# A change to a kernel

A Trainium2 kernel in raw Bass for eight cores. Each change is traced through the code before it is run; then its result is given, and at the end why.

## The inputs

From the reference program:

~~~python
D_MODEL = 1024
BATCH = 1
SEQ = 1024
DEPTH = 1
CHUNK = 64
EPS = 1e-6
A_WIDTH = 512
CONV_WIDTH_A = 3
N_HEADS = 8
N_KV_HEADS = 2
HEAD_DIM = 64
WINDOW = 128
WINDOW_CHUNKS = WINDOW // CHUNK
SGU_LEN = 128
SGU_GROUPS = 4
SGU_WIDTH = 512
SGU_GROUP_DIM = SGU_WIDTH // SGU_GROUPS
N_BRANCH = 3
BRANCH_WIDTH = 512
D_FF = 2816
CONV_WIDTH_F = 3
SPLIT_SIZES = (A_WIDTH, A_WIDTH, A_WIDTH,
               N_HEADS * HEAD_DIM, N_KV_HEADS * HEAD_DIM, N_KV_HEADS * HEAD_DIM,
               SGU_WIDTH, SGU_WIDTH,
               N_BRANCH * D_MODEL)
D_IN = sum(SPLIT_SIZES)
SPLIT_POINTS = [int(c) for c in np.cumsum(SPLIT_SIZES)[:-1]]
kernel_name = 'hybrid_gated_conv_swa_sgu_convffn'
_drawn_inputs = setup_inputs
def setup_inputs(seed: int = 0) -> dict:
    key = jax.random.key(seed)
    ks = jax.random.split(key, 17)
    f32 = jnp.float32
    nrm = lambda k, shape, scale: jax.random.normal(k, shape, f32) * scale
    return {
        'x': nrm(ks[0], (BATCH, SEQ, D_MODEL), 1.0),
        'mix_norm_g': 1.0 + nrm(ks[1], (DEPTH, D_MODEL), 0.02),
        'w_in': nrm(ks[2], (DEPTH, D_MODEL, D_IN), D_MODEL ** -0.5),
        'b_in': nrm(ks[3], (DEPTH, D_IN), 0.02),
        'conv_a_w': nrm(ks[4], (DEPTH, CONV_WIDTH_A, A_WIDTH), CONV_WIDTH_A ** -0.5),
        'q_norm_g': 1.0 + nrm(ks[5], (DEPTH, HEAD_DIM), 0.02),
        'k_norm_g': 1.0 + nrm(ks[6], (DEPTH, HEAD_DIM), 0.02),
        'attn_sink': nrm(ks[7], (DEPTH, N_HEADS), 0.5),
        'sgu_norm_g': 1.0 + nrm(ks[8], (DEPTH, SGU_WIDTH), 0.02),
        'sgu_w': nrm(ks[9], (DEPTH, SGU_GROUPS, SGU_LEN, SGU_LEN), SGU_LEN ** -0.5),
        'sgu_b': 1.0 + nrm(ks[10], (DEPTH, SGU_GROUPS, SGU_LEN), 0.02),
        'w_branch': nrm(ks[11], (DEPTH, N_BRANCH, BRANCH_WIDTH, D_MODEL), BRANCH_WIDTH ** -0.5),
        'w_out': nrm(ks[12], (DEPTH, D_MODEL, D_MODEL), D_MODEL ** -0.5),
        'ffn_norm_g': 1.0 + nrm(ks[13], (DEPTH, D_MODEL), 0.02),
        'w_up': nrm(ks[14], (DEPTH, D_MODEL, 2 * D_FF), D_MODEL ** -0.5),
        'conv_f_w': nrm(ks[15], (DEPTH, CONV_WIDTH_F, 2 * D_FF), CONV_WIDTH_F ** -0.5),
        'w_down': nrm(ks[16], (DEPTH, D_FF, D_MODEL), D_FF ** -0.5),
    }
def setup_inputs(seed=0):
    import zlib
    import numpy as np
    out = dict(_drawn_inputs(seed))
    spreads = {}
    factors = {'q_norm_g': 8.0,
     'k_norm_g': 8.0,
     'attn_sink': 8.0,
     'sgu_norm_g': 8.0,
     'sgu_b': 8.0,
     'ffn_norm_g': 4.257}
    for name, (base, spread) in spreads.items():
        noise = np.random.default_rng([zlib.crc32(name.encode()), seed]).standard_normal(out[name].shape)
        drawn = base * np.exp(spread * noise) if base else spread * noise
        out[name] = __import__('jax').numpy.asarray(drawn.astype(out[name].dtype))
    for name, factor in factors.items():
        out[name] = (out[name] * factor).astype(out[name].dtype)
    return out
~~~

## The kernel

This version passes the check below. Parts that the changes do not touch are left out, as marked.

~~~python
from contextlib import ExitStack
import concourse.bass as bass
from concourse import mybir
F32 = mybir.dt.float32
F32R = mybir.dt.float32r
ALU = mybir.AluOpType
ACT = mybir.ActivationFunctionType
AX_X = mybir.AxisListType.X
CORES = 8
P = 128
SEQ = 1024
D = 1024
KD = D // P
BR = 512
KB = BR // P
OWN = SEQ // CORES
FRAME = 2 * OWN
HALO = 2
W = HALO + OWN
WA = 2 * HALO + OWN
T2 = FRAME - W
HD = 64
CHUNK = 64
SG = 4
SVV = BR + P
FF_TILES = 22
EPS = 1e-6
TILES = 10
BLOCK = KD * P
RING = 8
SPLIT = 3
EARLY_DOWN = (9, 11, 13)
C_MIX, C_FFN, C_BIAS = 0, 8, 16
N_BIAS = 45
C_CONVF = C_BIAS + N_BIAS
C_CONVA = C_CONVF + 2 * FF_TILES * 3
C_QG = C_CONVA + KB * 3
C_KG, C_SGU, C_SINK, C_MASK = C_QG + 1, C_QG + 2, C_QG + 6, C_QG + 16
C_HEADS = C_QG + 17
C_IDENT = C_HEADS + P
N_CONST = C_IDENT + P
Z_K, Z_Q, Z_U, Z_A, Z_GA, Z_GC, Z_GB, Z_OUT, Z_UP = 0, 1, 5, 9, 21, 37, 53, 69, 77
Z_END = Z_UP + 2 * FF_TILES
BIAS_OF = {Z_K: 0, Z_Q: 1, Z_U: 5, Z_GC: 9, Z_A: 17, Z_GA: 29, Z_GB: 37}
ACT_READS = list(range(Z_U, Z_A)) + list(range(Z_A, Z_GA, 3)) + list(range(Z_GA, Z_OUT, 2))
DVE_READS = [z for z in range(Z_END) if z not in ACT_READS]
DOWN_UNITS = FF_TILES // 2
SVV_UNITS = 3
STREAM = [("kq", i) for i in range(3)] + [("u", i) for i in range(2)] + [("a", i) for i in range(6)]
STREAM += [("svv", i) for i in range(SVV_UNITS)]
for _stage in ("ga", "gc", "gb"):
    STREAM += [(_stage, i) for i in range(KD)]
STREAM += [("out", i) for i in range(KD // 2)]
for _r in range(FF_TILES):
    STREAM += [("up", _r)]
    if _r in EARLY_DOWN:
        STREAM += [("down", EARLY_DOWN.index(_r))]
STREAM += [("down", i) for i in range(SPLIT, DOWN_UNITS)]
POOL_SPLITS = [0] + [SVV_UNITS + i for i in range(SPLIT)]
UNIT = {name: n for n, name in enumerate(STREAM)}
def unit_of(z):
    for z0, stage in ((Z_UP, "up"), (Z_OUT, "out"), (Z_GB, "gb"), (Z_GC, "gc"), (Z_GA, "ga"), (Z_A, "a"), (Z_U, "u"),
                      (Z_K, "kq")):
        if z >= z0:
            return UNIT[stage, (z - z0) // 2], (z - z0) % 2 * BLOCK
LAST_Z = {unit_of(z)[0]: z for z in range(Z_END)}
class Count:
    def __init__(self):
        self.n = 0
    def up(self):
        self.n += 1
        return self.n
def hybrid_layer(nc, x, w_kq, w_svv, w_u, w_gc, w_a, w_ga, w_gb, w_out, w_up, w_down, const, rows, sgu_wt,
                 alibi, out):
    with ExitStack() as ctx:
        def sb(name, shape, dt=F32):
            return ctx.enter_context(nc.sbuf_tensor(name, shape, dt))
        def sem(name):
            return ctx.enter_context(nc.semaphore(name))
        ring = sb("ring", [P, RING, 2 * BLOCK])
        split_hi = sb("split_hi", [P, SPLIT * 2 * BLOCK], F32R)
        split_lo = sb("split_lo", [P, SPLIT * 2 * BLOCK], F32R)
        const_sb = sb("const_sb", [P, N_CONST])
        rows_sb = sb("rows_sb", [P, SVV + SG * W])
        sgu_wt_sb = sb("sgu_wt_sb", [P, SG, P])
        ones = sb("ones", [P, P])
        eps = sb("eps", [P, 1])
        power = sb("power", [P, 1])
        xt = sb("xt", [P, KD, FRAME])
        rms_x = sb("rms_x", [P, FRAME])
        rs_x = sb("rs_x", [P, FRAME])
        h = sb("h", [P, KD, FRAME])
        k_own = sb("k_own", [P, 2, FRAME])
        q_main = sb("q_main", [P, 2, 4, CHUNK])
        q_halo = sb("q_halo", [P, P])
# ... lines 96 to 110 left out
        x1 = sb("x1", [P, KD, W])
# ... lines 112 to 115 left out
        h_hi = parts_hi[:, 0:KD * FRAME].rearrange("p (k t) -> p k t", k=KD)
        h_lo = parts_lo[:, 0:KD * FRAME].rearrange("p (k t) -> p k t", k=KD)
        act_hi = parts_hi[:, :].rearrange("p (k t) -> p k t", k=FF_TILES)
        act_lo = parts_lo[:, :].rearrange("p (k t) -> p k t", k=FF_TILES)
        probs = sb("probs", [P, TILES * P])
        x1_sq = h[:, :, 0:W]
        xg = ring[:, RING - 1, :].rearrange("p (k t) -> p k t", k=KD)
        a_c, a_ch = (t[:, :, :].rearrange("p k t -> p (k t)")[:, 0:KB * WA].rearrange("p (j t) -> p j t", j=KB)
                     for t in (merged, x1))
        scratch = sb("scratch", [P, 4 * FRAME + 4 * 4 * W])
        place = [0]
        def short(n):
            place[0] += n
            assert place[0] <= scratch.shape[1]
            return scratch[:, place[0] - n:place[0]]
        x_sq = short(KD * FRAME).rearrange("p (k t) -> p k t", k=KD)
        place[0] = 0
        k_raw, k_sq, rms_k, rs_k = (short(FRAME) for _ in range(4))
        q_raw, q_sq, rms_q, rs_q = (short(4 * W) for _ in range(4))
# ... lines 135 to 143 left out
        psum = ctx.enter_context(nc.psum_tensor("psum", [P, 8, 512], F32))
        def bank(n, width):
            return psum[:, n, 0:width]
# ... lines 147 to 149 left out
        def col(c):
            return const_sb[:, c:c + 1]
        def bias(z0, i):
            return col(C_BIAS + BIAS_OF[z0] + i)
        ident = const_sb[:, C_IDENT:C_IDENT + P]
        head_ones = const_sb[:, C_HEADS:C_HEADS + P]
        unit_in = [sem(f"unit_in{n}") for n in range(RING)]
        x_in = [sem(f"x_in{n}") for n in range(4)]
        const_in = sem("const_in")
        rows_in = sem("rows_in")
        sgu_wt_in = sem("sgu_wt_in")
        alibi_in = sem("alibi_in")
        k_in = sem("k_in")
        heads_in = sem("heads_in")
        out_done = sem("out_done")
        made = sem("made")
        masked = sem("masked")
        x_squared = sem("x_squared")
        x_gained = sem("x_gained")
        x_added = sem("x_added")
        x_summed = sem("x_summed")
        x_rooted = sem("x_rooted")
        x_scale = sem("x_scale")
        h_ready = sem("h_ready")
        h_split = sem("h_split")
        split_hi_done = sem("split_hi_done")
        split_done = sem("split_done")
        pool_split = sem("pool_split")
        z_done = sem("z_done")
        act_read = sem("act_read")
        dve_read = sem("dve_read")
        qk_biased = sem("qk_biased")
        qk_squared = sem("qk_squared")
        qk_summed = sem("qk_summed")
        qk_rooted = sem("qk_rooted")
        k_ready = sem("k_ready")
        q_ready = sem("q_ready")
        sv_done = sem("sv_done")
# ... lines 188 to 223 left out
        def read_of(z):
            return (act_read, ACT_READS.index(z) + 1) if z in ACT_READS else (dve_read, DVE_READS.index(z) + 1)
        def split_index(n):
            stage, i = STREAM[n]
            return i if stage == "svv" else SVV_UNITS + i
        def loaded(n):
            return unit_in[n % RING], 16 * (n // RING + 1)
        def split_wait(i):
            if i in POOL_SPLITS:
                return pool_split, POOL_SPLITS.index(i) + 1
            return split_done, i + 1 - sum(p < i for p in POOL_SPLITS)
        def freed(n):
            return split_wait(split_index(n)) if STREAM[n][0] in ("svv", "down") else (z_done, LAST_Z[n] + 1)
        def unit_width(n):
            return KD * SVV - 2 * 2 * BLOCK if STREAM[n] == ("svv", 2) else 2 * BLOCK
# ... lines 239 to 241 left out
        block = ctx.enter_context(nc.Block())
        @block.sync
        def _(sp):
            pairs = {"kq": w_kq, "u": w_u, "a": w_a, "out": w_out, "up": w_up, "down": w_down}
            gated = {"gc": w_gc, "ga": w_ga, "gb": w_gb}
            def load(n):
                stage, i = STREAM[n]
                if n >= RING:
                    sp.wait_ge(*freed(n - RING))
                if n == RING - 1:
                    sp.wait_ge(z_done, Z_U)
                    sp.wait_ge(h_ready, KD)
                slot = ring[:, n % RING, :]
                if (stage, i) == ("kq", 2):
                    dst, src = slot[:, 0:BLOCK], w_kq[4]
                elif stage == "svv":
                    dst, src = slot[:, 0:unit_width(n)], w_svv[:, i * 2 * BLOCK:i * 2 * BLOCK + unit_width(n)]
                elif stage in gated:
                    dst, src = slot[:, 0:BLOCK + BR], gated[stage][i]
                else:
                    dst = slot.rearrange("p (b n) -> p b n", b=2)
                    src = pairs[stage][2 * i:2 * i + 2].rearrange("b p n -> p b n")
                sp.dma_start(dst, src).then_inc(unit_in[n % RING], 16)
            def load_x(n):
                sp.dma_start(xt[:, 2 * n:2 * n + 2, :], x[:, 2 * n:2 * n + 2, :]).then_inc(x_in[n], 16)
            load_x(0)
            sp.dma_start(const_sb[:, 0:C_HEADS], const[:, 0:C_HEADS]).then_inc(const_in, 16)
            sp.dma_start(ring[:, 0, 0:BLOCK], w_kq[0]).then_inc(k_in, 16)
            for n in range(1, 4):
                load_x(n)
            sp.dma_start(ring[:, 0, BLOCK:2 * BLOCK], w_kq[1]).then_inc(unit_in[0], 16)
            load(1)
            sp.dma_start(const_sb[:, C_HEADS:N_CONST], const[:, C_HEADS:N_CONST]).then_inc(heads_in, 16)
            for n in range(2, len(STREAM)):
                load(n)
                if STREAM[n] == ("svv", SVV_UNITS - 1):
                    sp.dma_start(rows_sb[:, :], rows.to_broadcast([P, SVV + SG * W])).then_inc(rows_in, 16)
                    sp.dma_start(sgu_wt_sb[:, :, :], sgu_wt).then_inc(sgu_wt_in, 16)
                if STREAM[n] == ("ga", 1):
                    sp.dma_start(probs[:, :], alibi).then_inc(alibi_in, 16)
            for half in range(2):
                cols = slice(half * 512, (half + 1) * 512)
                sp.wait_ge(out_ready, half + 1)
                sp.dma_start(out[:, cols], x1_rows[:, cols]).then_inc(out_done, 16)
            sp.wait_ge(out_done, 32)
        @block.gpsimd
        def _(pool):
            pool.memset(ones[:, :], 1.0).then_inc(made, 1)
            pool.memset(eps[:, :], EPS).then_inc(made, 1)
            pool.memset(power[:, :], -0.5).then_inc(made, 1)
            pool.memset(q_halo[:, :], 0.0).then_inc(made, 1)
            pool.wait_ge(made, 4)
            pool.memset(k_own[HD:P, 0, :], 0.0).then_inc(made, 1)
            pool.wait_ge(made, 5)
            pool.memset(k_own[0:HD, 1, :], 0.0).then_inc(made, 1)
            pool.wait_ge(made, 6)
            def split_unit(n):
                part = split_slot(n)
                pool.wait_ge(split_hi_done, split_index(n) + 1)
                pool.tensor_tensor(split_lo[:, part], ring[:, n % RING, :], split_hi[:, part].bitcast(F32),
                                   ALU.subtract).then_inc(pool_split, 1)
                pool.wait_ge(*split_wait(split_index(n)))
            split_unit(UNIT["svv", 0])
            pool.wait_ge(sgu_wt_in, 16)
            pool.memset(sgu_wt_sb[CHUNK:P, :, 0:CHUNK], 0.0).then_inc(masked, 1)
            pool.wait_ge(masked, 1)
            for grp in range(2):
                pool.wait_ge(sv_squared, grp + 1)
                pool.tensor_scalar(meansq[:, grp:grp + 1], sumsq[:, grp:grp + 1], 1.0 / BR, EPS,
                                   ALU.mult, ALU.add).then_inc(sv_mean, 1)
                pool.wait_ge(sv_mean, grp + 1)
                pool.tensor_tensor(rs_sv[:, grp:grp + 1], meansq[:, grp:grp + 1], power[:, :],
                                   ALU.pow).then_inc(sv_scale, 1)
            pool.wait_ge(sv_biased, 4)
            pool.wait_ge(sv_scale, 2)
            pool.tensor_copy(v_mid[0:HD, :], sv[0:HD, 1, BR:SVV]).then_inc(v_ready, 1)
            pool.wait_ge(v_ready, 1)
            pool.tensor_copy(v_mid[HD:P, :], sv[HD:P, 0, BR:SVV]).then_inc(v_ready, 1)
            pool.wait_ge(v_ready, 2)
            for i in range(1, KD):
                pool.wait_ge(x1_squared, i + 1)
                pool.tensor_tensor(x1_sq[:, 0, :], x1_sq[:, 0, :], x1_sq[:, i, :], ALU.add).then_inc(x1_added, 1)
                pool.wait_ge(x1_added, i)
            for d in range(SPLIT):
                split_unit(UNIT["down", d])
        @block.scalar
        def _(act):
            def split_unit(n):
                stage, i = STREAM[n]
                act.wait_ge(*loaded(n))
                if stage == "down" and i >= SPLIT:
                    act.wait_ge(down_used, i - SPLIT + 1)
                elif stage == "down":
                    act.wait_ge(sv_done, 4)
                act.activation(split_hi[:, split_slot(n)], ring[:, n % RING, 0:unit_width(n)],
                               ACT.Copy).then_inc(split_hi_done, 1)
            def read(z, dst, func, c, width=W):
                act.wait_ge(z_done, z + 1)
                act.activation(dst, bank(z % 4, width), func, bias=col(C_BIAS + c)).then_inc(act_read, 1)
            for n in range(4):
                act.wait_ge(x_in[n], 16)
                act.activation(x_sq[:, 2 * n:2 * n + 2, :], xt[:, 2 * n:2 * n + 2, :], ACT.Square).then_inc(x_squared, 1)
            act.wait_ge(made, 2)
            act.wait_ge(x_summed, 1)
            act.activation(rms_x[:, :], bank(5, FRAME), ACT.Sqrt, bias=eps[:, :], scale=1.0 / D).then_inc(x_rooted, 1)
            act.wait_ge(const_in, 16)
            def add_bias(z, rows_of, squares_of):
                act.wait_ge(*read_of(z))
                act.activation(squares_of, rows_of, ACT.Square, bias=col(C_BIAS + z)).then_inc(qk_squared, 1)
                act.activation(rows_of, rows_of, ACT.Identity, bias=col(C_BIAS + z)).then_inc(qk_biased, 1)
            add_bias(Z_K, k_raw, k_sq)
            act.wait_ge(h_ready, KD)
            act.activation(h_hi, h[:, :, :], ACT.Copy).then_inc(h_split, 1)
            for j in range(4):
                add_bias(Z_Q + j, q_raw[:, j * W:(j + 1) * W], q_sq[:, j * W:(j + 1) * W])
            act.wait_ge(qk_summed, 1)
            act.activation(rms_k, bank(4, FRAME), ACT.Sqrt, bias=eps[:, :], scale=1.0 / HD).then_inc(qk_rooted, 1)
            for g in range(SG):
                read(Z_U + g, u[:, g, :], ACT.Gelu_apprx_tanh, BIAS_OF[Z_U] + g)
            for j in range(KB):
                read(Z_A + 3 * j, a_c[:, j, :], ACT.Identity, BIAS_OF[Z_A] + 3 * j, WA)
                if j == 0:
                    act.wait_ge(qk_summed, 2)
                    act.activation(rms_q.rearrange("p (a b) -> p a b", a=2), psum[:, 6:8, 0:2 * W], ACT.Sqrt,
                                   bias=eps[:, :], scale=1.0 / HD).then_inc(qk_rooted, 1)
                if j == KB - 2:
                    for i in range(SVV_UNITS):
                        split_unit(UNIT["svv", i])
            for grp in range(2):
                rows_v = sv[:, grp, 0:BR]
                act.wait_ge(sv_biased, 2 * grp + 2)
# ... lines 373 to 417 left out
        def _(dve):
            n = Count()
            def stepped(instruction):
                instruction.then_inc(dve_step, 1)
                dve.wait_ge(dve_step, n.up())
            def split_unit(m):
                part = split_slot(m)
                dve.wait_ge(split_hi_done, split_index(m) + 1)
                dve.tensor_tensor(split_lo[:, part], ring[:, m % RING, 0:unit_width(m)], split_hi[:, part].bitcast(F32),
                                  ALU.subtract).then_inc(split_done, 1)
            dve.wait_ge(const_in, 16)
            adds = 0
            for c in range(4):
                dve.wait_ge(x_in[c], 16)
                for k in range(2 * c, 2 * c + 2):
                    dve.tensor_scalar(xg[:, k, :], xt[:, k, :], col(C_MIX + k), None, ALU.mult).then_inc(x_gained, 1)
                dve.wait_ge(x_squared, c + 1)
                for k in range(max(2 * c, 1), 2 * c + 2):
                    if adds:
                        dve.wait_ge(x_added, adds)
                    dve.tensor_tensor(x_sq[:, 0, :], x_sq[:, 0, :], x_sq[:, k, :], ALU.add).then_inc(x_added, 1)
                    adds += 1
            dve.tensor_scalar(q_scale[:, :], col(C_QG), HD ** -0.5, None, ALU.mult).then_inc(dve_step, 1)
            n.up()
            dve.wait_ge(x_rooted, 1)
            dve.reciprocal(rs_x[:, :], rms_x[:, :]).then_inc(x_scale, 1)
            dve.wait_ge(x_scale, 1)
            def scale_product(z, dst, width=W):
                dve.wait_ge(z_done, z + 1)
                dve.tensor_tensor(dst, bank(z % 4, width), rs_x[:, FRAME - width:FRAME], ALU.mult).then_inc(dve_read, 1)
            scale_product(Z_K, k_raw, FRAME)
            scale_product(Z_Q, q_raw[:, 0:W])
            dve.wait_ge(x_gained, KD)
            for k in range(KD):
                dve.tensor_tensor(h[:, k, :], xg[:, k, :], rs_x[:, :], ALU.mult).then_inc(h_ready, 1)
            for j in range(1, 4):
                scale_product(Z_Q + j, q_raw[:, j * W:(j + 1) * W])
            dve.wait_ge(h_split, 1)
            dve.wait_ge(h_ready, KD)
            dve.tensor_tensor(h_lo, h[:, :, :], h_hi.bitcast(F32), ALU.subtract).then_inc(h_split, 1)
            dve.wait_ge(qk_rooted, 1)
            stepped(dve.reciprocal(rs_k, rms_k))
            dve.wait_ge(made, 6)
            dve.wait_ge(qk_biased, 1)
            for g in range(2):
                half = slice(g * HD, (g + 1) * HD)
                dve.scalar_tensor_tensor(out=k_own[half, g, :], in0=k_raw[half, :], scalar=const_sb[half, C_KG:C_KG + 1],
                                         in1=rs_k[half, :], op0=ALU.mult, op1=ALU.mult).then_inc(k_ready, 1)
            def norm_q(j):
                dve.wait_ge(qk_rooted, 2)
                dve.wait_ge(qk_biased, 5)
                every = slice(j * W, (j + 1) * W)
                main, halo = slice(j * W + HALO, (j + 1) * W), slice(j * W, j * W + HALO)
                stepped(dve.reciprocal(rs_q[:, every], rms_q[:, every]))
                dve.scalar_tensor_tensor(out=q_main[:, :, j, :], in0=q_raw[:, main].rearrange("p (c t) -> p c t", t=CHUNK),
                                         scalar=q_scale[:, :], in1=rs_q[:, main].rearrange("p (c t) -> p c t", t=CHUNK),
                                         op0=ALU.mult, op1=ALU.mult).then_inc(q_ready, 1)
                dve.scalar_tensor_tensor(out=q_halo[:, j * HALO:(j + 1) * HALO], in0=q_raw[:, halo], scalar=q_scale[:, :],
                                         in1=rs_q[:, halo], op0=ALU.mult, op1=ALU.mult).then_inc(q_ready, 1)
# ... lines 477 to 482 left out
            def branch_a(j):
                z = Z_A + 3 * j
                dve.wait_ge(*read_of(z))
                dve.wait_ge(z_done, z + 2)
                dve.scalar_tensor_tensor(out=a_ch[:, j, :], in0=bank((z + 1) % 4, WA), scalar=bias(Z_A, 3 * j + 1),
                                         in1=a_c[:, j, :], op0=ALU.add, op1=ALU.mult).then_inc(dve_read, 1)
                dve.wait_ge(*read_of(z + 1))
                stepped(dve.tensor_scalar(a_ch[:, j, 0:2 * HALO], a_ch[:, j, 0:2 * HALO], col(C_MASK), None, ALU.mult))
                taps(y_a[:, j, :], a_ch[:, j, :], W, C_CONVA + 3 * j, dve_step)
                dve.wait_ge(dve_step, n.up())
                dve.wait_ge(z_done, z + 3)
                dve.scalar_tensor_tensor(out=y_a[:, j, :], in0=bank((z + 2) % 4, W), scalar=bias(Z_A, 3 * j + 2),
                                         in1=y_a[:, j, :], op0=ALU.add, op1=ALU.mult).then_inc(dve_read, 1)
            for j in range(KB):
                branch_a(j)
                if j in (1, 2):
                    norm_q(j - 1)
                if j == KB - 2:
                    split_unit(UNIT["svv", 1])
                    split_unit(UNIT["svv", 2])
            norm_q(2)
            norm_q(3)
            dve.wait_ge(rows_in, 16)
            for grp in range(2):
                for half in range(2):
                    cols = slice(half * SVV // 2, (half + 1) * SVV // 2)
                    dve.wait_ge(sv_done, 2 * grp + half + 1)
                    dve.tensor_tensor(sv[:, grp, cols], bank(4 + 2 * grp + half, SVV // 2), rows_sb[:, cols],
                                      ALU.add).then_inc(sv_biased, 1)
# ... lines 512 to 587 left out
            for i in range(KD):
                z = Z_OUT + i
                dve.wait_ge(z_done, z + 1)
                dve.tensor_tensor(x1[:, i, :], bank(z % 4, W), xt[:, i, T2:FRAME], ALU.add).then_inc(dve_read, 1)
                dve.wait_ge(*read_of(z))
                dve.tensor_scalar(x1_g[:, i, :], x1[:, i, :], col(C_FFN + i), None, ALU.mult).then_inc(x1_gained, 1)
            dve.wait_ge(x1_rooted, 1)
            stepped(dve.reciprocal(rs_x1[:, :], rms_x1[:, :]))
# ... lines 596 to 619 left out
            for half in range(2):
                cols = slice(half * 512, (half + 1) * 512)
                dve.wait_ge(down_done, half + 1)
                dve.tensor_tensor(x1_rows[:, cols], bank(4 + half, 512), x1_rows[:, cols], ALU.add).then_inc(out_ready, 1)
        @block.tensor
        def _(pe):
            def product(z, moving, width=W, tiles=KD, first=0, ready=None):
                n, at = unit_of(z)
                pe.wait_ge(*((k_in, 16) if z == Z_K else loaded(n)))
                if z >= 4:
                    pe.wait_ge(*read_of(z - 4))
                for k in range(tiles):
                    if ready:
                        pe.wait_ge(*ready(k))
                    mm = pe.matmul(bank(z % 4, width), ring[:, n % RING, at + k * P:at + (k + 1) * P],
                                   moving[:, k, first:first + width], start=k == 0, stop=k == tiles - 1)
                mm.then_inc(z_done, 1)
            def from_h(z, width=W):
                product(z, h, width, first=FRAME - width, ready=lambda k: (h_ready, k + 1))
            def from_xg(z, width=W):
                product(z, xg, width, first=FRAME - width, ready=lambda k: (x_gained, k + 1))
            def sums(dst, of, squares):
                return pe.matmul(dst, of, squares, start=True, stop=True)
            from_xg(Z_K, FRAME)
            pe.wait_ge(made, 1)
            pe.wait_ge(x_added, KD - 1)
            sums(bank(5, FRAME), ones[:, :], x_sq[:, 0, :]).then_inc(x_summed, 1)
            for j in range(4):
                from_xg(Z_Q + j)
            pe.wait_ge(heads_in, 16)
            pe.wait_ge(qk_squared, 1)
            sums(bank(4, FRAME), head_ones, k_sq).then_inc(qk_summed, 1)
            for g in range(SG):
                from_h(Z_U + g)
            pe.wait_ge(qk_squared, 5)
            sums(bank(6, 2 * W), head_ones, q_sq[:, 0:2 * W])
            sums(bank(7, 2 * W), head_ones, q_sq[:, 2 * W:4 * W]).then_inc(qk_summed, 1)
            def conv_products(j):
                from_h(Z_A + 3 * j, WA)
                from_h(Z_A + 3 * j + 1, WA)
                from_h(Z_A + 3 * j + 2)
            for j in range(KB):
                conv_products(j)
            pe.wait_ge(h_split, 2)
            pe.wait_ge(qk_rooted, 2)
            for grp in range(2):
                tokens = slice(grp * OWN, (grp + 1) * OWN)
                for half in range(2):
# ... lines 668 to 689 left out
            def score():
                pe.wait_ge(q_ready, 8)
                pe.wait_ge(k_ready, 2)
                pe.wait_ge(qk_rooted, 2)
                pe.wait_ge(mix_read, 2)
                for c in range(2):
                    window = ((OWN, CHUNK), (CHUNK, CHUNK)) if c == 0 else ((OWN, P),)
                    for g in range(2):
                        for pair in range(2):
                            at = (2 * g + pair) * P
                            for first, width in window:
                                pe.matmul(psum[:, 4 + c, at:at + width],
                                          q_main[:, c, 2 * pair:2 * pair + 2, :].rearrange("p j t -> p (j t)"),
                                          k_own[:, g, first:first + width], start=True, stop=True)
                                at += width
                for g in range(2):
                    mm = pe.matmul(psum[:, 6, g * P:(g + 1) * P], q_halo[:, :], k_own[:, g, 0:P], start=True, stop=True)
                mm.then_inc(scored, 1)
# ... lines 708 to 774 left out
def build(nc, shapes):
    args = [nc.dram_tensor(k, s, F32, kind="ExternalInput").ap() for k, s in shapes]
    out = nc.dram_tensor("out", (OWN, D), F32, kind="ExternalOutput").ap()
    hybrid_layer(nc, *args, out)
def kernel(**inputs):
# ... lines 780 to 786 left out
    half = np.arange(HD)
# ... lines 788 to 795 left out
    def gated(n, rows):
        return np.concatenate([blocks(w_in, gate_cols[n]), blocks(wb[n][rows], every)], axis=2)
# ... lines 798 to 823 left out
    shared = {
        "w_kq": blocks(w_in, np.concatenate([ko + tile, q_cols])),
        "w_svv": w_in[:, svv_cols].reshape(KD, P, SVV).transpose(1, 0, 2).reshape(P, KD * SVV),
        "w_u": blocks(w_in, u_cols),
        "w_gc": gated(2, np.arange(BR)),
        "w_a": blocks(w_in, a_cols),
# ... lines 830 to 835 left out
    rows = np.concatenate([b_in[svv_cols], np.concatenate([sgu_b[:, P - HALO:], sgu_b], axis=1).reshape(-1)])[None, :]
    sgu_wt = a["sgu_w"][0].transpose(2, 0, 1)
    padded = np.concatenate([np.zeros((OWN, D), f), a["x"][0]])
    in_maps = []
    shared = {k: np.ascontiguousarray(v) for k, v in shared.items()}
    rows, sgu_wt = np.ascontiguousarray(rows), np.ascontiguousarray(sgu_wt)
    for core in range(CORES):
        frame = padded[core * OWN:core * OWN + FRAME]
        const = np.concatenate([
            a["mix_norm_g"][0].reshape(KD, P).T, a["ffn_norm_g"][0].reshape(KD, P).T, b_in[bias_cols].reshape(-1, P).T,
            conv_f, conv_a, np.tile(a["q_norm_g"][0], 2)[:, None], np.tile(a["k_norm_g"][0], 2)[:, None],
# ... lines 847 to 849 left out
        if core == 0:
            alibi[np.broadcast_to(key[None] < OWN, alibi.shape)] = -1e30
        in_maps.append({
            "x": np.ascontiguousarray(frame.reshape(FRAME, KD, P).transpose(2, 1, 0)), **shared,
            "const": np.ascontiguousarray(const), "rows": rows, "sgu_wt": sgu_wt,
            "alibi": np.ascontiguousarray(alibi.reshape(P, TILES * P)),
        })
# ... lines 857 to 862 left out
~~~

## The check

Each version is built for the chip and then run in the instruction-level simulator with its race detector on. The run must end, and the outputs must be finite and agree with the reference within bounds. A version can fail by a data race, a semaphore race, a deadlock, NaN or inf, wrong values, a read of memory that it has not written, or a refusal by the build. The simulator fills memory that was never written with NaN and refuses most reads of bytes that still belong to an earlier tile. The race detector takes semaphore waits and drains, with what follows from them, as order. Queue order serves between TensorE's matmuls and transposes, except in the row-tile case below; on another engine it does not order a compute instruction's write after an earlier compute instruction's read, whatever the distance. It also counts as data races, when nothing orders them, two engines on one PSUM bank and 32-partition quadrant, reads included; two matmuls from different row tiles of one tiling mode into one bank and quadrant; and two Pool instructions in which different Q7 cores both read or both write the same 16 partitions, the cores being counted from each operand's start partition. A wait on an engine's compute instruction covers its earlier compute instructions. Most reads of SBUF or PSUM bytes last written under another tensor's name are refused, padding included.

## Change 1, to the kernel above

~~~diff
--- before.py
+++ after.py
@@ -18,7 +18,7 @@
 HALO = 2
 W = HALO + OWN
 WA = 2 * HALO + OWN
-T2 = FRAME - W
+TP = FRAME - WA
 HD = 64
 CHUNK = 64
 SG = 4
@@ -39,15 +39,15 @@
 C_HEADS = C_QG + 17
 C_IDENT = C_HEADS + P
 N_CONST = C_IDENT + P
-Z_K, Z_Q, Z_U, Z_A, Z_GA, Z_GC, Z_GB, Z_OUT, Z_UP = 0, 1, 5, 9, 21, 37, 53, 69, 77
+Z_Q, Z_U, Z_K, Z_A, Z_GA, Z_GC, Z_GB, Z_OUT, Z_UP = 0, 4, 8, 9, 21, 37, 53, 69, 77
 Z_END = Z_UP + 2 * FF_TILES
 BIAS_OF = {Z_K: 0, Z_Q: 1, Z_U: 5, Z_GC: 9, Z_A: 17, Z_GA: 29, Z_GB: 37}
 ACT_READS = list(range(Z_U, Z_A)) + list(range(Z_A, Z_GA, 3)) + list(range(Z_GA, Z_OUT, 2))
 DVE_READS = [z for z in range(Z_END) if z not in ACT_READS]
 DOWN_UNITS = FF_TILES // 2
 SVV_UNITS = 3
-STREAM = [("kq", i) for i in range(3)] + [("u", i) for i in range(2)] + [("a", i) for i in range(6)]
-STREAM += [("svv", i) for i in range(SVV_UNITS)]
+STREAM = [("q", 0), ("q", 1), ("u", 0), ("u", 1), ("k", 0), ("a", 0), ("a", 1), ("a", 2)]
+STREAM += [("svv", 0), ("a", 3), ("svv", 1), ("a", 4), ("svv", 2), ("a", 5)]
 for _stage in ("ga", "gc", "gb"):
     STREAM += [(_stage, i) for i in range(KD)]
 STREAM += [("out", i) for i in range(KD // 2)]
@@ -59,8 +59,8 @@
 POOL_SPLITS = [0] + [SVV_UNITS + i for i in range(SPLIT)]
 UNIT = {name: n for n, name in enumerate(STREAM)}
 def unit_of(z):
-    for z0, stage in ((Z_UP, "up"), (Z_OUT, "out"), (Z_GB, "gb"), (Z_GC, "gc"), (Z_GA, "ga"), (Z_A, "a"), (Z_U, "u"),
-                      (Z_K, "kq")):
+    for z0, stage in ((Z_UP, "up"), (Z_OUT, "out"), (Z_GB, "gb"), (Z_GC, "gc"), (Z_GA, "ga"), (Z_A, "a"), (Z_K, "k"),
+                      (Z_U, "u"), (Z_Q, "q")):
         if z >= z0:
             return UNIT[stage, (z - z0) // 2], (z - z0) % 2 * BLOCK
 LAST_Z = {unit_of(z)[0]: z for z in range(Z_END)}
@@ -70,7 +70,7 @@
     def up(self):
         self.n += 1
         return self.n
-def hybrid_layer(nc, x, w_kq, w_svv, w_u, w_gc, w_a, w_ga, w_gb, w_out, w_up, w_down, const, rows, sgu_wt,
+def hybrid_layer(nc, x_own, x_prev, w_kq, w_svv, w_u, w_gc, w_a, w_ga, w_gb, w_out, w_up, w_down, const, rows, sgu_wt,
                  alibi, out):
     with ExitStack() as ctx:
         def sb(name, shape, dt=F32):
@@ -86,7 +86,8 @@
         ones = sb("ones", [P, P])
         eps = sb("eps", [P, 1])
         power = sb("power", [P, 1])
-        xt = sb("xt", [P, KD, FRAME])
+        xo = sb("xo", [P, KD, WA])
+        xp = sb("xp", [P, KD, TP])
         rms_x = sb("rms_x", [P, FRAME])
         rs_x = sb("rs_x", [P, FRAME])
         h = sb("h", [P, KD, FRAME])
@@ -119,7 +120,7 @@
         act_lo = parts_lo[:, :].rearrange("p (k t) -> p k t", k=FF_TILES)
         probs = sb("probs", [P, TILES * P])
         x1_sq = h[:, :, 0:W]
-        xg = ring[:, RING - 1, :].rearrange("p (k t) -> p k t", k=KD)
+        xg = ring[:, RING - 1, 0:KD * WA].rearrange("p (k t) -> p k t", k=KD)
         a_c, a_ch = (t[:, :, :].rearrange("p k t -> p (k t)")[:, 0:KB * WA].rearrange("p (j t) -> p j t", j=KB)
                      for t in (merged, x1))
         scratch = sb("scratch", [P, 4 * FRAME + 4 * 4 * W])
@@ -128,7 +129,8 @@
             place[0] += n
             assert place[0] <= scratch.shape[1]
             return scratch[:, place[0] - n:place[0]]
-        x_sq = short(KD * FRAME).rearrange("p (k t) -> p k t", k=KD)
+        x_sq = short(KD * WA).rearrange("p (k t) -> p k t", k=KD)
+        xp_sq = probs[:, 0:KD * TP].rearrange("p (k t) -> p k t", k=KD)
         place[0] = 0
         k_raw, k_sq, rms_k, rs_k = (short(FRAME) for _ in range(4))
         q_raw, q_sq, rms_q, rs_q = (short(4 * W) for _ in range(4))
@@ -159,7 +161,8 @@
         rows_in = sem("rows_in")
         sgu_wt_in = sem("sgu_wt_in")
         alibi_in = sem("alibi_in")
-        k_in = sem("k_in")
+        first_in = [sem(f"first_in{n}") for n in range(3)]
+        xp_in = sem("xp_in")
         heads_in = sem("heads_in")
         out_done = sem("out_done")
         made = sem("made")
@@ -171,6 +174,7 @@
         x_rooted = sem("x_rooted")
         x_scale = sem("x_scale")
         h_ready = sem("h_ready")
+        hp_ready = sem("hp_ready")
         h_split = sem("h_split")
         split_hi_done = sem("split_hi_done")
         split_done = sem("split_done")
@@ -178,10 +182,13 @@
         z_done = sem("z_done")
         act_read = sem("act_read")
         dve_read = sem("dve_read")
-        qk_biased = sem("qk_biased")
-        qk_squared = sem("qk_squared")
-        qk_summed = sem("qk_summed")
-        qk_rooted = sem("qk_rooted")
+        q_squared = sem("q_squared")
+        q_biased = sem("q_biased")
+        q_summed = sem("q_summed")
+        q_rooted = sem("q_rooted")
+        k_squared = sem("k_squared")
+        k_summed = sem("k_summed")
+        k_rooted = sem("k_rooted")
         k_ready = sem("k_ready")
         q_ready = sem("q_ready")
         sv_done = sem("sv_done")
@@ -242,7 +249,7 @@
         block = ctx.enter_context(nc.Block())
         @block.sync
         def _(sp):
-            pairs = {"kq": w_kq, "u": w_u, "a": w_a, "out": w_out, "up": w_up, "down": w_down}
+            pairs = {"u": w_u, "a": w_a, "out": w_out, "up": w_up, "down": w_down}
             gated = {"gc": w_gc, "ga": w_ga, "gb": w_gb}
             def load(n):
                 stage, i = STREAM[n]
@@ -252,8 +259,8 @@
                     sp.wait_ge(z_done, Z_U)
                     sp.wait_ge(h_ready, KD)
                 slot = ring[:, n % RING, :]
-                if (stage, i) == ("kq", 2):
-                    dst, src = slot[:, 0:BLOCK], w_kq[4]
+                if stage == "k":
+                    dst, src = slot[:, 0:BLOCK], w_kq[0]
                 elif stage == "svv":
                     dst, src = slot[:, 0:unit_width(n)], w_svv[:, i * 2 * BLOCK:i * 2 * BLOCK + unit_width(n)]
                 elif stage in gated:
@@ -263,16 +270,24 @@
                     src = pairs[stage][2 * i:2 * i + 2].rearrange("b p n -> p b n")
                 sp.dma_start(dst, src).then_inc(unit_in[n % RING], 16)
             def load_x(n):
-                sp.dma_start(xt[:, 2 * n:2 * n + 2, :], x[:, 2 * n:2 * n + 2, :]).then_inc(x_in[n], 16)
+                sp.dma_start(xo[:, 2 * n:2 * n + 2, :], x_own[n]).then_inc(x_in[n], 16)
+            def load_q(j, first, past, done):
+                at = j % 2 * BLOCK
+                sp.dma_start(ring[:, j // 2, at + first:at + past], w_kq[1 + j][:, first:past]).then_inc(done, 16)
             load_x(0)
             sp.dma_start(const_sb[:, 0:C_HEADS], const[:, 0:C_HEADS]).then_inc(const_in, 16)
-            sp.dma_start(ring[:, 0, 0:BLOCK], w_kq[0]).then_inc(k_in, 16)
-            for n in range(1, 4):
-                load_x(n)
-            sp.dma_start(ring[:, 0, BLOCK:2 * BLOCK], w_kq[1]).then_inc(unit_in[0], 16)
-            load(1)
+            load_q(0, 0, BLOCK // 2, first_in[0])
+            load_x(1)
+            load_x(2)
+            load_q(0, BLOCK // 2, BLOCK, first_in[1])
+            load_x(3)
+            load_q(1, 0, BLOCK, unit_in[0])
+            load_q(2, 0, BLOCK, first_in[2])
+            load_q(3, 0, BLOCK, unit_in[1])
+            sp.dma_start(xp[:, :, :], x_prev).then_inc(xp_in, 16)
+            load(2)
             sp.dma_start(const_sb[:, C_HEADS:N_CONST], const[:, C_HEADS:N_CONST]).then_inc(heads_in, 16)
-            for n in range(2, len(STREAM)):
+            for n in range(3, len(STREAM)):
                 load(n)
                 if STREAM[n] == ("svv", SVV_UNITS - 1):
                     sp.dma_start(rows_sb[:, :], rows.to_broadcast([P, SVV + SG * W])).then_inc(rows_in, 16)
@@ -301,7 +316,6 @@
                 pool.tensor_tensor(split_lo[:, part], ring[:, n % RING, :], split_hi[:, part].bitcast(F32),
                                    ALU.subtract).then_inc(pool_split, 1)
                 pool.wait_ge(*split_wait(split_index(n)))
-            split_unit(UNIT["svv", 0])
             pool.wait_ge(sgu_wt_in, 16)
             pool.memset(sgu_wt_sb[CHUNK:P, :, 0:CHUNK], 0.0).then_inc(masked, 1)
             pool.wait_ge(masked, 1)
@@ -340,33 +354,42 @@
                 act.activation(dst, bank(z % 4, width), func, bias=col(C_BIAS + c)).then_inc(act_read, 1)
             for n in range(4):
                 act.wait_ge(x_in[n], 16)
-                act.activation(x_sq[:, 2 * n:2 * n + 2, :], xt[:, 2 * n:2 * n + 2, :], ACT.Square).then_inc(x_squared, 1)
+                act.activation(x_sq[:, 2 * n:2 * n + 2, :], xo[:, 2 * n:2 * n + 2, :], ACT.Square).then_inc(x_squared, 1)
             act.wait_ge(made, 2)
             act.wait_ge(x_summed, 1)
-            act.activation(rms_x[:, :], bank(5, FRAME), ACT.Sqrt, bias=eps[:, :], scale=1.0 / D).then_inc(x_rooted, 1)
+            act.activation(rms_x[:, TP:FRAME], bank(5, WA), ACT.Sqrt, bias=eps[:, :], scale=1.0 / D).then_inc(x_rooted, 1)
             act.wait_ge(const_in, 16)
-            def add_bias(z, rows_of, squares_of):
-                act.wait_ge(*read_of(z))
-                act.activation(squares_of, rows_of, ACT.Square, bias=col(C_BIAS + z)).then_inc(qk_squared, 1)
-                act.activation(rows_of, rows_of, ACT.Identity, bias=col(C_BIAS + z)).then_inc(qk_biased, 1)
-            add_bias(Z_K, k_raw, k_sq)
-            act.wait_ge(h_ready, KD)
-            act.activation(h_hi, h[:, :, :], ACT.Copy).then_inc(h_split, 1)
-            for j in range(4):
-                add_bias(Z_Q + j, q_raw[:, j * W:(j + 1) * W], q_sq[:, j * W:(j + 1) * W])
-            act.wait_ge(qk_summed, 1)
-            act.activation(rms_k, bank(4, FRAME), ACT.Sqrt, bias=eps[:, :], scale=1.0 / HD).then_inc(qk_rooted, 1)
+            def bias_q(j):
+                rows_q = q_raw[:, j * W:(j + 1) * W]
+                act.wait_ge(*read_of(Z_Q + j))
+                act.activation(q_sq[:, j * W:(j + 1) * W], rows_q, ACT.Square,
+                               bias=bias(Z_Q, j)).then_inc(q_squared, 1)
+                act.activation(rows_q, rows_q, ACT.Identity, bias=bias(Z_Q, j)).then_inc(q_biased, 1)
+            bias_q(0)
+            act.wait_ge(xp_in, 16)
+            act.activation(xp_sq, xp[:, :, :], ACT.Square).then_inc(x_squared, 1)
+            for j in range(1, 4):
+                bias_q(j)
+            act.wait_ge(q_summed, 1)
+            act.activation(rms_q.rearrange("p (a b) -> p a b", a=2), psum[:, 6:8, 0:2 * W], ACT.Sqrt,
+                           bias=eps[:, :], scale=1.0 / HD).then_inc(q_rooted, 1)
+            act.wait_ge(x_summed, 2)
+            act.activation(rms_x[:, 0:TP], bank(5, TP), ACT.Sqrt, bias=eps[:, :], scale=1.0 / D).then_inc(x_rooted, 1)
             for g in range(SG):
                 read(Z_U + g, u[:, g, :], ACT.Gelu_apprx_tanh, BIAS_OF[Z_U] + g)
+            act.wait_ge(h_ready, KD)
+            act.wait_ge(hp_ready, KD)
+            act.activation(h_hi, h[:, :, :], ACT.Copy).then_inc(h_split, 1)
+            act.wait_ge(z_done, Z_K + 1)
+            act.activation(k_sq, bank(Z_K % 4, FRAME), ACT.Square, bias=bias(Z_K, 0)).then_inc(k_squared, 1)
+            read(Z_K, k_raw, ACT.Identity, BIAS_OF[Z_K], FRAME)
             for j in range(KB):
                 read(Z_A + 3 * j, a_c[:, j, :], ACT.Identity, BIAS_OF[Z_A] + 3 * j, WA)
                 if j == 0:
-                    act.wait_ge(qk_summed, 2)
-                    act.activation(rms_q.rearrange("p (a b) -> p a b", a=2), psum[:, 6:8, 0:2 * W], ACT.Sqrt,
-                                   bias=eps[:, :], scale=1.0 / HD).then_inc(qk_rooted, 1)
-                if j == KB - 2:
-                    for i in range(SVV_UNITS):
-                        split_unit(UNIT["svv", i])
+                    act.wait_ge(k_summed, 1)
+                    act.activation(rms_k, bank(4, FRAME), ACT.Sqrt, bias=eps[:, :], scale=1.0 / HD).then_inc(k_rooted, 1)
+                else:
+                    split_unit(UNIT["svv", j - 1])
             for grp in range(2):
                 rows_v = sv[:, grp, 0:BR]
                 act.wait_ge(sv_biased, 2 * grp + 2)
@@ -426,46 +449,53 @@
                 dve.tensor_tensor(split_lo[:, part], ring[:, m % RING, 0:unit_width(m)], split_hi[:, part].bitcast(F32),
                                   ALU.subtract).then_inc(split_done, 1)
             dve.wait_ge(const_in, 16)
-            adds = 0
             for c in range(4):
                 dve.wait_ge(x_in[c], 16)
                 for k in range(2 * c, 2 * c + 2):
-                    dve.tensor_scalar(xg[:, k, :], xt[:, k, :], col(C_MIX + k), None, ALU.mult).then_inc(x_gained, 1)
+                    dve.tensor_scalar(xg[:, k, :], xo[:, k, :], col(C_MIX + k), None, ALU.mult).then_inc(x_gained, 1)
                 dve.wait_ge(x_squared, c + 1)
                 for k in range(max(2 * c, 1), 2 * c + 2):
-                    if adds:
-                        dve.wait_ge(x_added, adds)
+                    if k > 1:
+                        dve.wait_ge(x_added, k - 1)
                     dve.tensor_tensor(x_sq[:, 0, :], x_sq[:, 0, :], x_sq[:, k, :], ALU.add).then_inc(x_added, 1)
-                    adds += 1
             dve.tensor_scalar(q_scale[:, :], col(C_QG), HD ** -0.5, None, ALU.mult).then_inc(dve_step, 1)
             n.up()
             dve.wait_ge(x_rooted, 1)
-            dve.reciprocal(rs_x[:, :], rms_x[:, :]).then_inc(x_scale, 1)
+            dve.reciprocal(rs_x[:, TP:FRAME], rms_x[:, TP:FRAME]).then_inc(x_scale, 1)
             dve.wait_ge(x_scale, 1)
             def scale_product(z, dst, width=W):
                 dve.wait_ge(z_done, z + 1)
                 dve.tensor_tensor(dst, bank(z % 4, width), rs_x[:, FRAME - width:FRAME], ALU.mult).then_inc(dve_read, 1)
-            scale_product(Z_K, k_raw, FRAME)
             scale_product(Z_Q, q_raw[:, 0:W])
             dve.wait_ge(x_gained, KD)
             for k in range(KD):
-                dve.tensor_tensor(h[:, k, :], xg[:, k, :], rs_x[:, :], ALU.mult).then_inc(h_ready, 1)
+                dve.tensor_tensor(h[:, k, TP:FRAME], xg[:, k, :], rs_x[:, TP:FRAME], ALU.mult).then_inc(h_ready, 1)
             for j in range(1, 4):
                 scale_product(Z_Q + j, q_raw[:, j * W:(j + 1) * W])
-            dve.wait_ge(h_split, 1)
-            dve.wait_ge(h_ready, KD)
-            dve.tensor_tensor(h_lo, h[:, :, :], h_hi.bitcast(F32), ALU.subtract).then_inc(h_split, 1)
-            dve.wait_ge(qk_rooted, 1)
-            stepped(dve.reciprocal(rs_k, rms_k))
-            dve.wait_ge(made, 6)
-            dve.wait_ge(qk_biased, 1)
-            for g in range(2):
-                half = slice(g * HD, (g + 1) * HD)
-                dve.scalar_tensor_tensor(out=k_own[half, g, :], in0=k_raw[half, :], scalar=const_sb[half, C_KG:C_KG + 1],
-                                         in1=rs_k[half, :], op0=ALU.mult, op1=ALU.mult).then_inc(k_ready, 1)
+            dve.wait_ge(x_squared, 5)
+            for k in range(1, KD):
+                if k > 1:
+                    dve.wait_ge(x_added, KD + k - 2)
+                dve.tensor_tensor(xp_sq[:, 0, :], xp_sq[:, 0, :], xp_sq[:, k, :], ALU.add).then_inc(x_added, 1)
+            dve.wait_ge(x_rooted, 2)
+            dve.reciprocal(rs_x[:, 0:TP], rms_x[:, 0:TP]).then_inc(x_scale, 1)
+            dve.wait_ge(x_scale, 2)
+            for k in range(KD):
+                dve.scalar_tensor_tensor(out=h[:, k, 0:TP], in0=xp[:, k, :], scalar=col(C_MIX + k), in1=rs_x[:, 0:TP],
+                                         op0=ALU.mult, op1=ALU.mult).then_inc(hp_ready, 1)
+            def norm_k():
+                dve.wait_ge(k_rooted, 1)
+                stepped(dve.reciprocal(rs_k, rms_k))
+                dve.wait_ge(made, 6)
+                dve.wait_ge(*read_of(Z_K))
+                for g in range(2):
+                    half = slice(g * HD, (g + 1) * HD)
+                    dve.scalar_tensor_tensor(out=k_own[half, g, :], in0=k_raw[half, :],
+                                             scalar=const_sb[half, C_KG:C_KG + 1], in1=rs_k[half, :],
+                                             op0=ALU.mult, op1=ALU.mult).then_inc(k_ready, 1)
             def norm_q(j):
-                dve.wait_ge(qk_rooted, 2)
-                dve.wait_ge(qk_biased, 5)
+                dve.wait_ge(q_rooted, 1)
+                dve.wait_ge(q_biased, 4)
                 every = slice(j * W, (j + 1) * W)
                 main, halo = slice(j * W + HALO, (j + 1) * W), slice(j * W, j * W + HALO)
                 stepped(dve.reciprocal(rs_q[:, every], rms_q[:, every]))
@@ -493,15 +523,18 @@
                 dve.wait_ge(z_done, z + 3)
                 dve.scalar_tensor_tensor(out=y_a[:, j, :], in0=bank((z + 2) % 4, W), scalar=bias(Z_A, 3 * j + 2),
                                          in1=y_a[:, j, :], op0=ALU.add, op1=ALU.mult).then_inc(dve_read, 1)
+            for j in range(4):
+                norm_q(j)
+            dve.wait_ge(h_split, 1)
+            dve.wait_ge(h_ready, KD)
+            dve.wait_ge(hp_ready, KD)
+            dve.tensor_tensor(h_lo, h[:, :, :], h_hi.bitcast(F32), ALU.subtract).then_inc(h_split, 1)
             for j in range(KB):
                 branch_a(j)
-                if j in (1, 2):
-                    norm_q(j - 1)
-                if j == KB - 2:
-                    split_unit(UNIT["svv", 1])
-                    split_unit(UNIT["svv", 2])
-            norm_q(2)
-            norm_q(3)
+                if j == 0:
+                    norm_k()
+                else:
+                    split_unit(UNIT["svv", j - 1])
             dve.wait_ge(rows_in, 16)
             for grp in range(2):
                 for half in range(2):
@@ -588,7 +621,7 @@
             for i in range(KD):
                 z = Z_OUT + i
                 dve.wait_ge(z_done, z + 1)
-                dve.tensor_tensor(x1[:, i, :], bank(z % 4, W), xt[:, i, T2:FRAME], ALU.add).then_inc(dve_read, 1)
+                dve.tensor_tensor(x1[:, i, :], bank(z % 4, W), xo[:, i, WA - W:WA], ALU.add).then_inc(dve_read, 1)
                 dve.wait_ge(*read_of(z))
                 dve.tensor_scalar(x1_g[:, i, :], x1[:, i, :], col(C_FFN + i), None, ALU.mult).then_inc(x1_gained, 1)
             dve.wait_ge(x1_rooted, 1)
@@ -625,43 +658,59 @@
         def _(pe):
             def product(z, moving, width=W, tiles=KD, first=0, ready=None):
                 n, at = unit_of(z)
-                pe.wait_ge(*((k_in, 16) if z == Z_K else loaded(n)))
+                if z == Z_Q:
+                    pe.wait_ge(first_in[0], 16)
+                elif z == Z_Q + 2:
+                    pe.wait_ge(first_in[2], 16)
+                else:
+                    pe.wait_ge(*loaded(n))
                 if z >= 4:
                     pe.wait_ge(*read_of(z - 4))
                 for k in range(tiles):
                     if ready:
                         pe.wait_ge(*ready(k))
+                    if z == Z_Q and k == KD // 2:
+                        pe.wait_ge(first_in[1], 16)
                     mm = pe.matmul(bank(z % 4, width), ring[:, n % RING, at + k * P:at + (k + 1) * P],
                                    moving[:, k, first:first + width], start=k == 0, stop=k == tiles - 1)
                 mm.then_inc(z_done, 1)
             def from_h(z, width=W):
                 product(z, h, width, first=FRAME - width, ready=lambda k: (h_ready, k + 1))
             def from_xg(z, width=W):
-                product(z, xg, width, first=FRAME - width, ready=lambda k: (x_gained, k + 1))
+                product(z, xg, width, first=WA - width, ready=lambda k: (x_gained, k + 1))
             def sums(dst, of, squares):
                 return pe.matmul(dst, of, squares, start=True, stop=True)
-            from_xg(Z_K, FRAME)
+            from_xg(Z_Q)
             pe.wait_ge(made, 1)
             pe.wait_ge(x_added, KD - 1)
-            sums(bank(5, FRAME), ones[:, :], x_sq[:, 0, :]).then_inc(x_summed, 1)
-            for j in range(4):
+            sums(bank(5, WA), ones[:, :], x_sq[:, 0, :]).then_inc(x_summed, 1)
+            for j in range(1, 4):
                 from_xg(Z_Q + j)
+            from_h(Z_U)
+            from_h(Z_U + 1)
             pe.wait_ge(heads_in, 16)
-            pe.wait_ge(qk_squared, 1)
-            sums(bank(4, FRAME), head_ones, k_sq).then_inc(qk_summed, 1)
-            for g in range(SG):
-                from_h(Z_U + g)
-            pe.wait_ge(qk_squared, 5)
+            pe.wait_ge(q_squared, 4)
             sums(bank(6, 2 * W), head_ones, q_sq[:, 0:2 * W])
-            sums(bank(7, 2 * W), head_ones, q_sq[:, 2 * W:4 * W]).then_inc(qk_summed, 1)
+            sums(bank(7, 2 * W), head_ones, q_sq[:, 2 * W:4 * W]).then_inc(q_summed, 1)
+            from_h(Z_U + 2)
+            pe.wait_ge(x_rooted, 1)
+            pe.wait_ge(x_added, 2 * (KD - 1))
+            sums(bank(5, TP), ones[:, :], xp_sq[:, 0, :]).then_inc(x_summed, 1)
+            from_h(Z_U + 3)
+            product(Z_K, h, FRAME, ready=lambda k: (hp_ready, k + 1))
             def conv_products(j):
                 from_h(Z_A + 3 * j, WA)
                 from_h(Z_A + 3 * j + 1, WA)
                 from_h(Z_A + 3 * j + 2)
             for j in range(KB):
                 conv_products(j)
+                if j == 0:
+                    pe.wait_ge(k_squared, 1)
+                    sums(bank(4, FRAME), head_ones, k_sq).then_inc(k_summed, 1)
             pe.wait_ge(h_split, 2)
-            pe.wait_ge(qk_rooted, 2)
+            pe.wait_ge(x_rooted, 2)
+            pe.wait_ge(q_rooted, 1)
+            pe.wait_ge(k_rooted, 1)
             for grp in range(2):
                 tokens = slice(grp * OWN, (grp + 1) * OWN)
                 for half in range(2):
@@ -690,7 +739,6 @@
             def score():
                 pe.wait_ge(q_ready, 8)
                 pe.wait_ge(k_ready, 2)
-                pe.wait_ge(qk_rooted, 2)
                 pe.wait_ge(mix_read, 2)
                 for c in range(2):
                     window = ((OWN, CHUNK), (CHUNK, CHUNK)) if c == 0 else ((OWN, P),)
@@ -840,7 +888,8 @@
     shared = {k: np.ascontiguousarray(v) for k, v in shared.items()}
     rows, sgu_wt = np.ascontiguousarray(rows), np.ascontiguousarray(sgu_wt)
     for core in range(CORES):
-        frame = padded[core * OWN:core * OWN + FRAME]
+        frame = padded[core * OWN:core * OWN + FRAME].reshape(FRAME, KD, P).transpose(2, 1, 0)
+        own, prev = np.ascontiguousarray(frame[:, :, TP:]), np.ascontiguousarray(frame[:, :, 0:TP])
         const = np.concatenate([
             a["mix_norm_g"][0].reshape(KD, P).T, a["ffn_norm_g"][0].reshape(KD, P).T, b_in[bias_cols].reshape(-1, P).T,
             conv_f, conv_a, np.tile(a["q_norm_g"][0], 2)[:, None], np.tile(a["k_norm_g"][0], 2)[:, None],
@@ -850,7 +899,7 @@
         if core == 0:
             alibi[np.broadcast_to(key[None] < OWN, alibi.shape)] = -1e30
         in_maps.append({
-            "x": np.ascontiguousarray(frame.reshape(FRAME, KD, P).transpose(2, 1, 0)), **shared,
+            "x_own": np.ascontiguousarray(own.reshape(P, 4, 2 * WA).transpose(1, 0, 2)), "x_prev": prev, **shared,
             "const": np.ascontiguousarray(const), "rows": rows, "sgu_wt": sgu_wt,
             "alibi": np.ascontiguousarray(alibi.reshape(P, TILES * P)),
         })
~~~

### Trace

1. The diff, hunk by hunk.
 - Constants: `T2` becomes `TP = FRAME - WA` = 256 − 132 = 124.
 - Products: Q is 0-3, U 4-7, K 8, A 9-20. `ACT_READS` now begins 4,5,6,7,8,9,12,15,18.
 - `STREAM` is reordered, with svv units between a units. `unit_of` follows. The `POOL_SPLITS` line is context only.
 - `xt` is split into `xo` and `xp`. `xg` and `x_sq` shrink, and `xp_sq` lies in `probs`.
 - Semaphores: `first_in`, `xp_in`, `hp_ready`, and separate q and k chains.
 - SP: `load_q`, new x loads, general loop from 3.
 - Pool: `split_unit(UNIT["svv", 0])` is removed.
 - ACT: q chain, second x root, K read from PSUM, svv splits at j = 1, 2, 3.
 - DVE: two-part `h`, `norm_k`, early `norm_q`, svv splits 0, 1, 2 at j = 1, 2, 3.
 - PE: new order and waits. Host: `x_own`, `x_prev`.

2. Stream numbering. q0=0, q1=1, u0=2, u1=3, k0=4, a0=5, a1=6, a2=7, svv0=8, a3=9, svv1=10, a4=11, svv2=12, a5=13, ga0=14, ga1=15, ga2=16. Slots are n mod 8: svv0 in 0, svv1 in 2, svv2 in 4, ga2 in 0. `LAST_Z` gives unit 0 → 1, unit 1 → 3, unit 4 → 8, unit 7 → 14.

3. Are the first weights covered? Z=0 waits `first_in[0]` before k=0 and `first_in[1]` at k=4, matching the two halves. Z=1 waits `unit_in[0]` ≥ 16, incremented only by `load_q(1, ...)`. Z=2 waits `first_in[2]`, and z=3 waits `unit_in[1]` ≥ 16. Unit 8 brings `unit_in[0]` to 32 after `z_done` ≥ 2, so its increment comes after the first was consumed. These hold.

4. Does unit 7 overwrite `xg` too soon? `xg` takes 8·132 = 1056 columns of slot 7. `load(7)` waits `z_done` ≥ 4, after all `from_xg` products, and `h_ready` ≥ 8, after DVE's reads. That closes it.

5. x chain. ACT raises `x_squared` to 4 for `xo` and to 5 for `xp`. DVE adds reach `x_added` 7, then 14; k=1 waits `x_squared` 5, k=2 waits 8, k=7 waits 13. PE overwrites bank 5 after `x_rooted` ≥ 1, so ACT's first read is finished. `rs_x` is written in two column ranges, each with an `x_scale` wait. `xp_sq` uses 992 of 1280 columns of `probs`. The alibi DMA follows `load(15)`, which waits `z_done` ≥ 15; PE passed the `xp_sq` sum long before, so the reader is finished.

6. Product reads. Z=4..7 wait `dve_read` 1..4. Z=8 waits `act_read` 1. Z=12, back in bank 0, waits `read_of(8)` = `act_read` 5, incremented by the second ACT read of K; a wait on it covers the earlier `k_sq` instruction. DVE order is 0,1,2,3,10,11,13,..., matching `DVE_READS`.

7. Can the early chains stall? ACT waits `q_summed` after four `bias_q`. PE reaches those sums after z=4 and z=5, which need `dve_read` 1 and 2. ACT then waits `x_summed` 2, issued after z=6, needing `dve_read` 3 and `x_added` 14; DVE reaches both before its first `norm_q`. Z=8 needs `hp_ready`, which needs `x_rooted` 2, given by ACT before it needs z=8. PE then does 9-11 and waits `k_squared`, which ACT gives before its read of z=9. No cycle here.

8. Scratch aliasing: does `k_raw` or `q_raw` hit live `x_sq`? DVE writes `q_raw` after `x_rooted` 1, which follows PE's sum. ACT writes `k_sq` later still. DVE's adds are covered through `x_added` 7 → PE → `x_summed`. Ordered.

9. New operands. `xo` gets [P, 2, 132] from `x_own[n]`, printed on the host as (P, 264). The counts agree at 264 per partition and both walk contiguously, but the dimensions are split differently; the printed lines do not show whether the builder minds, and the Trainium skill does not say. Every column of `xo` (8·132) and `xp` (8·124) is written before its first read. `h` gets both parts before `h_hi`, through `h_ready` and `hp_ready`. The residual reads `xo[:, i, 2:132]`, 130 columns, equal to the old last 130.

10. Who now meets the waits on svv unit 0? `POOL_SPLITS` still evaluates to [0, 3, 4, 5]. `split_wait(0)` is `if i in POOL_SPLITS: return pool_split, POOL_SPLITS.index(i) + 1`, that is `pool_split` ≥ 1. Before the change Pool's call for svv 0 incremented it. That call is gone, and DVE's split of svv 0 does `.then_inc(split_done, 1)`. The only remaining increments of `pool_split` come from `for d in range(SPLIT): split_unit(UNIT["down", d])` at the end of the Pool block.

11. Who needs `pool_split` ≥ 1 before that? SP at n=16: `sp.wait_ge(*freed(n - RING))` is `freed(8)`; `STREAM[8]` is ("svv", 0), so it is `split_wait(0)`. SP sits in `load(16)` with units 16 onward unissued.

12. Can Pool reach the increment without unit 16? It must pass `pool.wait_ge(x1_squared, i + 1)` for i up to 7. `x1` is computed by DVE after `z_done` ≥ Z_OUT + 1 = 70, and that product needs `loaded(UNIT["out", 0])`, beyond unit 16. Even without that, Pool's split for down 0 waits `split_hi_done` ≥ 4, and ACT's fourth high split waits the load of down 0, later still. So SP waits for Pool and Pool waits for data that SP has yet to load. The cycle is closed.

13. Does PE stall even earlier? Its svv product lines are left out; if they call `split_wait(0)` they stop on the same value. They are not needed for the finding. There is also an off-by-one: `split_wait(1)` gives `split_done` ≥ 1, now met by DVE's split of svv 0. That would let a reader or the reload of unit 10's slot go early. SP cannot reach `load(18)`, the reload of that slot. For PE, whether a reader waits on unit 1 before unit 0 is unseen.

14. Weighing. The early q, x and k chains are ordered by their new waits. The missing `pool_split` increment stops the run on every schedule, at `load(16)`. The possible race on svv 1 would come first only if hidden PE lines take unit 1 without unit 0. A refusal of the differently split `x_own` DMA is a smaller possibility. The forecast is a deadlock: `POOL_SPLITS` still names a split that Pool no longer makes.

Verdict before the run: it deadlocks (chance of passing: 2 in 100).

### Result

The version failed with a data race.

~~~text
RaceCondition: Single-core race (core 0)
WRITE(q_halo) without proper synchronization with prior op WRITE(q_halo) which is Pool instruction #8, but this WRITE is only synchronized with Pool instructions through #6.
Prior Instruction I-219 :  PL Memset out=[dt.float32@q_halo_set:[[128, 128], [1, 128]]] mode=Const constant=0  update:S[made]++1
Current Instruction I-641 : DVE TensorScalarPtr out=[dt.float32@q_halo_set:[[128, 128], [1, 2]]] in=[dt.float32@scratch_set+1024:[[3104, 128], [1, 2]], dt.float32@q_scale_set:[[1, 128], [1, 1]], dt.float32@scratch_set+2584:[[3104, 128], [1, 2]]] op0=AluOpType.mult reverse0=False op1=AluOpType.mult reverse1=False apply_transpose=False is_tensor_scalar_addr=False is_scalar_tensor_tensor=True is_tensor_tensor_scan=False negate_second_output=False  update:S[q_ready]++1
~~~

## Trying a fix

The message names two writes of `q_halo`: Pool's memset, Pool instruction #8, and DVE's `scalar_tensor_tensor` in `norm_q`, ordered only through Pool #6. Pool sets `ones`, `eps`, `power`, `q_halo` in turn, so `q_halo` raises `made` to 4. DVE inherits only ACT's `made` ≥ 2. Its own `dve.wait_ge(made, 6)` used to precede every `norm_q`; the change put it in `norm_k`, then called `norm_q` four times before `branch_a(0)`. A late memset could erase normalized halo queries. The wait must precede that loop; there it also covers the `k_own` memsets for `norm_k`. Separately, steps 10 to 12 hold: `POOL_SPLITS` still assigns svv 0 to Pool, although DVE now makes it. Its 0 must go, so that `split_wait` counts DVE's splits 0, 1, 2 as `split_done` 1, 2, 3.

~~~diff
--- before.py
+++ after.py
@@ -57,5 +57,5 @@
         STREAM += [("down", EARLY_DOWN.index(_r))]
 STREAM += [("down", i) for i in range(SPLIT, DOWN_UNITS)]
-POOL_SPLITS = [0] + [SVV_UNITS + i for i in range(SPLIT)]
+POOL_SPLITS = [SVV_UNITS + i for i in range(SPLIT)]
 UNIT = {name: n for n, name in enumerate(STREAM)}
 def unit_of(z):
@@ -487,5 +487,4 @@
                 dve.wait_ge(k_rooted, 1)
                 stepped(dve.reciprocal(rs_k, rms_k))
-                dve.wait_ge(made, 6)
                 dve.wait_ge(*read_of(Z_K))
                 for g in range(2):
@@ -524,4 +523,5 @@
                 dve.scalar_tensor_tensor(out=y_a[:, j, :], in0=bank((z + 2) % 4, W), scalar=bias(Z_A, 3 * j + 2),
                                          in1=y_a[:, j, :], op0=ALU.add, op1=ALU.mult).then_inc(dve_read, 1)
+            dve.wait_ge(made, 6)
             for j in range(4):
                 norm_q(j)
~~~

Pool's six memsets wait on nothing outside Pool, so the moved wait orders both `q_halo` and `k_own` without a cycle. Dropping 0 makes `load(16)` wait for DVE's first split, and the Pool down splits become `pool_split` 1 to 3. Later DVE splits begin at `split_done` 4. The left-out PE lines likely use `split_wait`; a literal count or a left-out scratch alias remains the main risk, smaller than the evidence for these two repairs. Chance of passing: 84 in 100.

The patched version passed the check.

The pass confirms that the moved wait orders Pool's memset before `norm_q`, and that the run ends once svv 0 counts on `split_done`; the patched version was not run on a chip. It is a cure that keeps the reordering. `made` ≥ 4 inside `norm_q` would also do, with 6 kept in `norm_k`; the patch gives up starting `norm_q` before the `k_own` memsets. Neither repair was run alone. The forecast's `split_wait` in left-out PE lines was a guess; the pass fits it, but those lines are not printed.

## Why change 1 failed

The rule for `q_halo` is the check's: only waits, drains and what follows from them order two engines, and before the change DVE's own wait on `made` did that for every `norm_q`. The rule for the svv splits is that the semaphore that their waiters test has to be raised once the split is made; Pool's removed call did so before.

The Trainium skill's architecture page calls unsynchronised access to one memory a real hazard. The memset waits on nothing outside Pool, but in the failed version no wait puts it before DVE's write. Whether a chip would show harm was not tested.

The trace in hindsight. Step 7 named DVE's "first `norm_q`" but tested only for stalls. It never listed what `norm_q` writes or who wrote `q_halo` before. Step 1 also left out that `dve.wait_ge(made, 6)` had moved into `norm_k`; following that line would have shown `norm_q(0)` running without it.

Steps 10 to 12 hold. The run stopped on the race first, so the deadlock was never seen in a run. In the patched version `split_wait(0)` asks for `split_done` ≥ 1, which DVE supplies, and step 13's early `split_wait(1)` becomes `split_done` ≥ 2.

Step 9's doubt about the differently split `x_own` DMA is settled: the build accepted it.

Step 14's sentence that the early q, x and k chains are ordered by their new waits is false for q: neither `q_rooted` nor `q_biased` covers the `q_halo` memset. Step 14 also ranked the deadlock first without asking what DVE does before the svv units, where the race is met.

To carry over. When a reordering moves a wait on another engine's work, or moves code ahead of that wait, list every buffer that the work reads or writes. Check that each conflicting access which relied on the wait is still ordered after that work, by a wait of its own or by what follows from other waits. When a piece of work moves to another engine, check that its waiters test the semaphore that the new engine raises.
